# A change to a kernel

A Trainium2 kernel in Tile. Each change is traced through the code before it is run; then its result is given, and at the end why.

## The inputs

From the reference program:

~~~python
D_MODEL = 2048
BATCH = 1
SEQ = 512
DEPTH = 2
CHUNK = 64
QBLOCK = 128
N_A_LAYERS = DEPTH // 2
N_B_LAYERS = DEPTH - N_A_LAYERS
EXPAND = 2
W_A = EXPAND * D_MODEL
POOL_WINDOWS = (2, 4, 8, 16)
N_POOL_GROUPS = len(POOL_WINDOWS)
G_A = W_A // N_POOL_GROUPS
N_HEADS = 16
QK_NOPE = 128
QK_ROPE = 64
QK_HEAD = QK_NOPE + QK_ROPE
V_HEAD = 128
KV_LORA = 512
Q_LORA = 512
W_B = N_HEADS * V_HEAD
ROPE_THETA = 10000.0
EPS = 1e-6
kernel_name = "yoco_pool_mla_gated_hybrid"
_drawn_inputs = setup_inputs
def setup_inputs(seed: int = 0) -> dict:
    key = jax.random.key(seed)
    ks = jax.random.split(key, 24)
    f32 = jnp.float32
    def w(k, shape, fan_in):
        return jax.random.normal(k, shape, f32) * (fan_in ** -0.5)
    def gain(k, shape):
        return 1.0 + 0.02 * jax.random.normal(k, shape, f32)
    x = jax.random.normal(ks[0], (BATCH, SEQ, D_MODEL), f32)
    offsets = jax.random.randint(ks[1], (BATCH,), 0, 64, dtype=jnp.int32) * CHUNK
    positions = (offsets[:, None] + jnp.arange(SEQ, dtype=jnp.int32)[None, :]).astype(jnp.int32)
    return {
        "x": x,
        "positions": positions,
        "a_norm_g": gain(ks[2], (N_A_LAYERS, D_MODEL)),
        "a_w_in": w(ks[3], (N_A_LAYERS, D_MODEL, 2 * W_A), D_MODEL),
        "a_w_group": w(ks[4], (N_A_LAYERS, N_POOL_GROUPS, G_A, G_A), G_A),
        "a_scale": gain(ks[5], (N_A_LAYERS, W_A)),
        "a_w_out": w(ks[6], (N_A_LAYERS, W_A, D_MODEL), W_A),
        "kv_norm_g": gain(ks[7], (D_MODEL,)),
        "kv_w_a": w(ks[8], (D_MODEL, KV_LORA + QK_ROPE), D_MODEL),
        "kv_latent_g": gain(ks[9], (KV_LORA,)),
        "kv_w_b": w(ks[10], (KV_LORA, N_HEADS * (QK_NOPE + V_HEAD)), KV_LORA),
        "k_norm_g": gain(ks[11], (QK_HEAD,)),
        "b_norm_g": gain(ks[12], (N_B_LAYERS, D_MODEL)),
        "b_w_in": w(ks[13], (N_B_LAYERS, D_MODEL, Q_LORA + W_B), D_MODEL),
        "b_q_latent_g": gain(ks[14], (N_B_LAYERS, Q_LORA)),
        "b_w_q_b": w(ks[15], (N_B_LAYERS, Q_LORA, N_HEADS * QK_HEAD), Q_LORA),
        "b_q_norm_g": gain(ks[16], (N_B_LAYERS, QK_HEAD)),
        "b_w_out": w(ks[17], (N_B_LAYERS, W_B, D_MODEL), W_B),
    }
def setup_inputs(seed=0):
    import zlib
    import numpy as np
    out = dict(_drawn_inputs(seed))
    spreads = {}
    factors = {'a_norm_g': 4.149,
     'a_scale': 5.993,
     'kv_norm_g': 8.0,
     'kv_latent_g': 8.0,
     'k_norm_g': 8.0,
     'b_norm_g': 8.0,
     'b_q_latent_g': 8.0,
     'b_q_norm_g': 8.0}
    for name, (base, spread) in spreads.items():
        noise = np.random.default_rng([zlib.crc32(name.encode()), seed]).standard_normal(out[name].shape)
        drawn = base * np.exp(spread * noise) if base else spread * noise
        out[name] = __import__('jax').numpy.asarray(drawn.astype(out[name].dtype))
    for name, factor in factors.items():
        out[name] = (out[name] * factor).astype(out[name].dtype)
    return out
~~~

## The kernel

This version passes the check below. Parts that the changes do not touch are left out, as marked.

~~~python
from contextlib import ExitStack
import concourse.bass as bass
import concourse.tile as tile
from concourse import mybir
from concourse._compat import with_exitstack
F32 = mybir.dt.float32
F32R = mybir.dt.float32r
I32 = mybir.dt.int32
AF = mybir.ActivationFunctionType
ALU = mybir.AluOpType
AX = mybir.AxisListType
P = 128
S = 512
D = 2048
KD = D // P
WA = 4096
NG = 4
WINS = (2, 4, 8, 16)
NH = 16
EPS = 1e-6
PAD = 16
C_GA = 0
C_ASC = C_GA + 16
C_GKV = C_ASC + 32
C_GB = C_GKV + 16
C_GKL = C_GB + 16
C_GQL = C_GKL + 4
C_GKN = C_GQL + 4
C_GQN = C_GKN + 1
C_GKR = C_GQN + 1
C_GQR = C_GKR + 64
C_INV = C_GQR + 64
C_RCNT = C_INV + 32
C_ID = C_RCNT + 16
C_END = C_ID + 128
PREP = "B k0 k1 k2 k3 K q0 q1 T0 T2 q2 T1 q3 T3 T4 S T5".split()
LEAD = 0.421
PACE = 1.091
@with_exitstack
def trunk_kernel(
    ctx: ExitStack,
    tc: tile.TileContext,
    xT: bass.AP,
    pos: bass.AP,
    cst: bass.AP,
    awin: bass.AP,
# ... lines 47 to 49 left out
    wkvr: bass.AP,
    wkvb: bass.AP,
    bwin: bass.AP,
    wqb: bass.AP,
    bwo: bass.AP,
    outT: bass.AP,
):
    nc = tc.nc
    V, A, G, T = nc.vector, nc.scalar, nc.gpsimd, nc.tensor
    const = ctx.enter_context(tc.tile_pool(name="const", bufs=1))
    rpool = ctx.enter_context(tc.tile_pool(name="rpool", bufs=2))
    spool = ctx.enter_context(tc.tile_pool(name="spool", bufs=4))
    dpool = ctx.enter_context(tc.tile_pool(name="dpool", bufs=16, space=bass.MemoryType.DRAM))
    def xt(shape=(P, S), dt=F32):
        return xpool.tile(list(shape), dt, tag="x", name="xt")
    def qt(shape=(P, S)):
        return qpool.tile(list(shape), F32, tag="q", name="qt")
    def at(dt=F32R, shape=(P, S)):
        return apool.tile(list(shape), dt, tag="a", name="at")
    def bt(shape=(P, S), dt=F32R):
        return bpool.tile(list(shape), dt, tag="b", name="bt")
    ca = ExitStack()
    tp = [None]
    def tt_(n=S, dt=F32):
        return tp[0].tile([P, n], dt, tag="t", name="tt_")
    def mm():
        return ps.tile([P, S], F32, tag="mm", name="mm", bufs=3)
    def sc():
        return ps.tile([P, S], F32, tag="sc", name="sc", bufs=2)
    def tr():
        return ps.tile([P, S], F32, tag="tr", name="tr", bufs=2)
    def f(ap):
        return ap.bitcast(F32)
    def dram():
        return dpool.tile([P, S], F32, tag="scr", name="scr", bufs=64)
    cs = const.tile([P, C_END], F32, name="cs")
    nc.scalar.dma_start(cs, cst)
    ident = cs[:, C_ID:C_ID + P]
    ones = const.tile([P, P], F32, name="ones")
    V.memset(ones, 1.0)
    warm = const.tile([P, 1], F32, name="warm")
    A.activation(warm, ones[:, 0:1], AF.Copy, scale=1.0)
    wloads = []
    def load_w(src, n, parts=None):
        raw = wpool.tile([P, S], F32, tag="raw", name="raw")
        if parts is None:
            hi = wpool.tile([P, S], F32R, tag="whi", name="whi", bufs=4)
            lo = wpool.tile([P, S], F32R, tag="wlo", name="wlo", bufs=4)
        else:
            hi, lo = parts(), parts()
        wloads.append(nc.sync.dma_start(raw[:, :n], src).ins)
        A.copy(hi[:, :n], raw[:, :n])
        V.tensor_tensor(lo[:, :n], raw[:, :n], f(hi[:, :n]), ALU.subtract)
        return hi, lo
    def proj(w, nk, xs, m=P, acc=None):
        acc = acc or mm()
        c = S // m if m == P else 4
        for k0 in range(0, nk, c):
            hi, lo = load_w(w[:, k0 * m:(k0 + c) * m], c * m)
            for j in range(c):
                k = k0 + j
                mm3(acc[:m, :], hi[:, j * m:(j + 1) * m], lo[:, j * m:(j + 1) * m], xs[k],
                    k == 0, k == nk - 1)
        return acc
    def mm3(dst, wh, wl, x, first, last):
        xh, xl = x
        T.matmul(dst, wh, xh, start=first, stop=False)
        T.matmul(dst, wh, xl, start=False, stop=False)
        T.matmul(dst, wl, xh, start=False, stop=last)
    def split(src, hi, lo):
        return A.copy(hi, src), V.tensor_tensor(lo, src, f(hi), ALU.subtract)
    def gsplit(src, gcol, hi, lo):
        g = cs[:, gcol:gcol + 1]
        A.activation(hi, src, AF.Copy, scale=g)
        V.scalar_tensor_tensor(lo, src, g, f(hi), ALU.mult, ALU.subtract)
    def rsqrt(v, y, a, n):
        V.tensor_scalar(y.bitcast(I32), v.bitcast(I32), -0.5, float(0x5F3759DF), ALU.mult, ALU.add)
        V.tensor_scalar(v, v, -0.5, None, ALU.mult)
        for _ in range(3):
            V.tensor_tensor(a, y, y, ALU.mult)
            V.tensor_tensor(a, a, v, ALU.mult)
            V.scalar_tensor_tensor(y, a, 1.5, y, ALU.add, ALU.mult)
    def norm_r(acc, n, p=None):
        p = tr() if p is None else p
        T.matmul(p, ones, acc, start=True, stop=True)
        v, a = tt_(), tt_()
        r = rpool.tile([P, S], F32, tag="r", name="r")
        V.tensor_scalar(v, p, 1.0 / n, EPS, ALU.mult, ALU.add)
        rsqrt(v, r, a, S)
        return r
    post = const.tile([P, 4], I32, name="post")
    nc.scalar.dma_start(post, pos)
    tabs = {}
    def rope_tables():
        pf = const.tile([P, 4], F32, name="pf")
        V.tensor_copy(pf, post)
        half_pi = const.tile([P, 1], F32, name="half_pi")
# ... lines 147 to 149 left out
        sn = const.tile([P, 4, 32], F32, name="sn")
        cn = const.tile([P, 4, 32], F32, name="cn")
# ... lines 152 to 163 left out
        A.activation(sn, ang, AF.Sin, scale=0.5)
        A.activation(cn, kk, AF.Sin, bias=half_pi, scale=-0.5)
# ... lines 166 to 169 left out
    def rope_gains(tcos, tsin, gc):
        cos, sin = tabs["cs"]
        g1 = cs[:, gc:gc + 32]
        g2 = cs[:, gc + 32:gc + 64]
        for t in range(4):
            V.tensor_tensor(tcos[:, t, 0:32], cos[:, t, :], g1, ALU.mult)
            V.tensor_tensor(tcos[:, t, 32:64], cos[:, t, :], g2, ALU.mult)
            V.scalar_tensor_tensor(tsin[:, t, 0:32], sin[:, t, :], -1.0, g2, ALU.mult, ALU.mult)
            V.tensor_tensor(tsin[:, t, 32:64], sin[:, t, :], g1, ALU.mult)
    H = 256
    NJ = KD // 2
# ... lines 181 to 192 left out
        prev, off = up, PAD
# ... lines 194 to 208 left out
    with ExitStack() as c1:
        xcp = {j: c1.enter_context(tc.tile_pool(name=f"xcp{j}", bufs=1, **tile_)) for j in (4, 2, 6, 5, 3, 1, 0, 7)}
        w7 = c1.enter_context(tc.tile_pool(name="w7", bufs=2, **tile_))
        ps7 = [c1.enter_context(tc.tile_pool(name=f"ps7{i}", bufs=1, space=bass.MemoryType.PSUM, **tile_))
               for i in range(2)]
        xh, xl = [None] * NJ, [None] * NJ
        def x_load(j):
            c = w7.tile([P, 8, H], F32, tag="raw", name="raw", bufs=3)
            nc.sync.dma_start(c[:, 2:8:5, :], xT[2 * j].rearrange("p (h t) -> p h t", h=2))
            return c
        def x_parts(j, c, hp):
            nc.sync.dma_start(c[:, 0:2, :], xT[2 * j + 1].rearrange("p (h t) -> p h t", h=2))
            hl = xcp[j].tile([P, 2, 7, H], F32R, tag="xc", name="xc")
            h, lo = hl[:, 0], hl[:, 1]
            xh[j], xl[j] = h, lo
            h12 = hp.tile([P, H], F32R, tag="h12", name="h12", bufs=NJ)
            l12 = hp.tile([P, H], F32R, tag="l12", name="l12", bufs=NJ)
            gsplit(c[:, 2, :], C_GA + 2 * j, h[:, 2, :], lo[:, 2, :])
            gsplit(c[:, 7, :], C_GA + 2 * j, h12, l12)
            gsplit(c[:, 0:2, :], C_GA + 2 * j + 1, h[:, 0:2, :], lo[:, 0:2, :])
            return h12, l12
        def x_sums(j, c):
            h, lo = xh[j], xl[j]
            for v, k in ((c[:, 2:8:5, :], 2 * j), (c[:, 0:2, :], 2 * j + 1)):
                A.activation(v, v, AF.Copy, scale=cs[:, C_GA + k:C_GA + k + 1])
            V.tensor_tensor(c[:, 3:5, :], c[:, 1:3, :], c[:, 7:8, :].broadcast_to([P, 2, H]), ALU.subtract)
            V.scalar_tensor_tensor(c[:, 5, :], c[:, 4, :], -1.0, c[:, 1, :], ALU.mult, ALU.subtract)
            V.scalar_tensor_tensor(c[:, 6, :], c[:, 5, :], -1.0, c[:, 0, :], ALU.mult, ALU.subtract)
            A.copy(h[:, 3:7, :], c[:, 3:7, :])
            V.tensor_tensor(lo[:, 3:7, :], c[:, 3:7, :], f(h[:, 3:7, :]), ALU.subtract)
        def w_combos(pair, q):
            c = w7.tile([P, 2, 8, P], F32, tag="raw", name="raw", bufs=3)
# ... lines 241 to 249 left out
            hi = w7.tile([P, 2, 7, P], F32R, tag="hi", name="hi")
            lo = w7.tile([P, 2, 7, P], F32R, tag="lo", name="lo")
# ... lines 252 to 255 left out
        def banks(n):
            return [ps7[n % 2].tile([P, 2, H], F32, tag=f"k{i}", name=f"k{i}") for i in range(4)]
        SEVEN = ((2, 0, 0, 0), (0, 6, 1, 0), (1, 2, 2, 0), (3, 4, 3, 0),
                 (5, 5, 0, 1), (6, 1, 1, 1), (4, 3, 2, 1))
        def seven(ks, w, j):
            hi, lo = w
            for wi, xi, b, h in SEVEN:
                dst = ks[b][:, h, :]
                first, last = j == 0 and h == 0, j == NJ - 1
                T.matmul(dst, hi[:, j % 2, wi, :], xh[j][:, xi, :], start=first, stop=False,
                         skip_group_check=True)
                T.matmul(dst, hi[:, j % 2, wi, :], xl[j][:, xi, :], start=False, stop=False,
                         skip_group_check=True)
                T.matmul(dst, lo[:, j % 2, wi, :], xh[j][:, xi, :], start=False, stop=last,
                         skip_group_check=True)
        def gather(ks, pair):
            e = epool.tile([P, 7, H], F32, tag="e", name="e")
# ... lines 273 to 287 left out
        with ExitStack() as c2:
            hp = c2.enter_context(tc.tile_pool(name="hp", bufs=2, **tile_))
            for j in range(NJ):
# ... lines 291 to 294 left out
                raw = hp.tile([P, 4, 2, P], F32, tag="hraw", name="hraw")
                hi = w7.tile([P, 4, 2, P], F32R, tag="hi", name="hi")
                lo = w7.tile([P, 4, 2, P], F32R, tag="lo", name="lo")
# ... lines 298 to 317 left out
        epool = c1.enter_context(tc.tile_pool(name="epool", bufs=2, **tile_))
        tp[0] = c1.enter_context(tc.tile_pool(name="tpool1", bufs=6, **tile_))
        for o in range(0, 4, 2):
            e = epool.tile([P, 7, H], F32, tag="e", name="e")
# ... lines 322 to 327 left out
        def squares(k):
            e = epool.tile([P, 7, H], F32, tag="e", name="e")
            x = e.rearrange("p a t -> p (a t)")[:, 0:2 * S].rearrange("p (k t) -> p k t", k=2)
            nc.sync.dma_start(x, xT[k:k + 2].rearrange("k p t -> p k t"))
            for i in range(2):
                A.activation(x[:, i, :] if k else sq[i], x[:, i, :], AF.Square)
                if k:
                    V.tensor_tensor(sq[i], sq[i], x[:, i, :], ALU.add)
        for n, pair in enumerate((*range(18, 32), *range(16))):
# ... lines 337 to 343 left out
            if n == 9:
                V.tensor_tensor(sq[0], sq[0], sq[1], ALU.add)
                p = ps7[0].tile([P, 2, H], F32, tag="k3", name="k3").rearrange("p h t -> p (h t)")
                ra[0] = norm_r(sq[0], D, p)
            gather(ks, pair)
    wpool = ctx.enter_context(tc.tile_pool(name="wpool", bufs=3, **tile_))
    apool = ctx.enter_context(tc.tile_pool(name="apool", bufs=32, **tile_))
    bpool = ctx.enter_context(tc.tile_pool(name="bpool", bufs=32, **tile_))
    xpool = ctx.enter_context(tc.tile_pool(name="xpool", bufs=11, **tile_))
    qpool = ctx.enter_context(tc.tile_pool(name="qpool", bufs=5, **tile_))
    tp[0] = ca.enter_context(tc.tile_pool(name="tpool2", bufs=6, **tile_))
    ps = ctx.enter_context(tc.tile_pool(name="ps", bufs=2, space=bass.MemoryType.PSUM, **tile_))
    xr = []
    def pooled_tile(g, o):
        x = tt_()
        if g:
            nc.sync.dma_start(x, raws[g * 8 + o])
        else:
            with tc.issue_after(loads[min(22 + o, 29) * (NJ // 2)]):
                nc.sync.dma_start(x, raws[g * 8 + o])
        if g:
            x = pool_tile(x, g * 8 + o in neg, WINS[g])
        hi, lo = at(), at()
        splits.append(split(x, hi, lo))
        return hi, lo
    def y_tile(g, o, pooled):
        z = tt_()
        nc.sync.dma_start(z, raws[32 + g * 8 + o])
        V.scalar_tensor_tensor(z, z, -1.0 if 32 + g * 8 + o in neg else 1.0, ra[0], ALU.mult, ALU.mult)
        A.activation(z, z, AF.Silu)
        acc2 = proj(awg[g, o], 8, pooled)
        c = C_ASC + g * 8 + o
        V.scalar_tensor_tensor(z, acc2, cs[:, c:c + 1], z, ALU.mult, ALU.mult)
        hi, lo = bt(), bt()
        split(z, hi, lo)
        return hi, lo
# ... lines 380 to 405 left out
    tp[0] = ctx.enter_context(tc.tile_pool(name="tpool3", bufs=7, **tile_))
    xkv, xb, spill = [], [], []
    accs = [tt_(), tt_()]
    for k in range(KD):
        hi, lo = at(), at()
        gsplit(xr[k], C_GKV + k, hi, lo)
        xkv.append((hi, lo))
        hi, lo = bt(), bt()
        gsplit(xr[k], C_GB + k, hi, lo)
        xb.append((hi, lo))
        if k < 2:
            A.activation(accs[k], xr[k], AF.Square)
        else:
            sq = tt_()
            A.activation(sq, xr[k], AF.Square)
            V.tensor_tensor(accs[k % 2], accs[k % 2], sq, ALU.add)
        dsp = dpool.tile([P, S], F32, tag="dsp", name="dsp")
        nc.sync.dma_start(dsp, xr[k])
        spill.append(dsp)
    V.tensor_tensor(accs[0], accs[0], accs[1], ALU.add)
    rb = [None]
    def latent(w, o, xin, dst):
        acc = proj(w, KD, xin)
        if rb[0] is None:
            rb[0] = norm_r(accs[0], D)
        V.tensor_tensor(dst, acc, rb[0], ALU.mult)
    def latent_norm(lat, gcol):
        ac = tt_()
        A.activation(ac, lat[0], AF.Square)
        for o in range(1, 4):
            sq = tt_()
            A.activation(sq, lat[o], AF.Square)
            V.tensor_tensor(ac, ac, sq, ALU.add)
        r = norm_r(ac, 512)
        res = []
        for o in range(4):
            V.scalar_tensor_tensor(lat[o], lat[o], cs[:, gcol + o:gcol + o + 1], r, ALU.mult, ALU.mult)
            hi, lo = at(), at()
            split(lat[o], hi, lo)
            res.append((hi, lo))
        return res
    cl = []
    for o in range(4):
        c = xt()
        latent(wkvc[o], o, xkv, c)
        cl.append(c)
    acc = mm()
    for k0 in range(0, KD, 4):
        raw = wpool.tile([P, S], F32, tag="raw", name="raw")
        wk = wpool.tile([P, S], F32R, tag="whi", name="whi", bufs=4)
        nc.sync.dma_start(raw[:, 0:256], wkvr[:, k0 * 64:(k0 + 4) * 64])
        rv = raw[:, 0:256].rearrange("p (k m) -> p k m", k=4)
        wv = wk.rearrange("p (k m) -> p k m", k=4)
        A.copy(wv[:, :, 0:64], rv)
        V.tensor_tensor(wv[:, :, 64:128], rv, f(wv[:, :, 0:64]), ALU.subtract)
        for j in range(4):
            k = k0 + j
            xh, xl = xkv[k]
            if k:
                T.matmul(acc[0:64, :], wv[:, j, 0:64], xl, start=False, stop=False)
            T.matmul(acc, wv[:, j, :], xh, start=(k == 0), stop=(k == KD - 1))
            if k == 0:
                T.matmul(acc[0:64, :], wv[:, j, 0:64], xl, start=False, stop=False)
    krT = tt_()
    V.tensor_tensor(krT, acc, rb[0], ALU.mult)
    pk = tr()
    for t in range(4):
        T.transpose(pk[:, t * P:(t + 1) * P], krT[:, t * P:(t + 1) * P], ident)
    krb, ktb = tt_(), tt_()
    kr = krb[:, 0:256].rearrange("p (t d) -> p t d", t=4)
    krt = krb[:, 256:512].rearrange("p (t d) -> p t d", t=4)
    tcos = ktb[:, 0:256].rearrange("p (t d) -> p t d", t=4)
    tsin = ktb[:, 256:512].rearrange("p (t d) -> p t d", t=4)
    pkv = pk.rearrange("p (t d) -> p t d", t=4)
    A.copy(kr, pkv[:, :, 0:64])
    V.tensor_tensor(kr, pkv[:, :, 64:128], kr, ALU.add)
    kr2 = const.tile([P, 4], F32, name="kr2")
    for t in range(4):
        junk = spool.tile([P, 192], mybir.dt.bfloat16, tag="junk", name="junk", bufs=2)
        A.activation(junk[:, 0:64], kr[:, t, :], AF.Square, accum_out=kr2[:, t:t + 1])
    rope_gains(tcos, tsin, C_GKR)
    krr = const.tile([P, 4, 64], F32, name="krr")
    V.tensor_tensor(krr, kr, tcos, ALU.mult)
    V.tensor_tensor(krt[:, :, 0:32], kr[:, :, 32:64], tsin[:, :, 0:32], ALU.mult)
    V.tensor_tensor(krt[:, :, 32:64], kr[:, :, 0:32], tsin[:, :, 32:64], ALU.mult)
    V.tensor_tensor(krr, krr, krt, ALU.add)
    qcos = const.tile([P, 4, 64], F32, name="qcos")
    qsin = const.tile([P, 4, 64], F32, name="qsin")
    rope_gains(qcos, qsin, C_GQR)
    cn = latent_norm(cl, C_GKL)
    ql = []
    for o in range(4):
        c = xt()
        latent(bwin[o], o, xb, c)
        ql.append(c)
    qn = latent_norm(ql, C_GQL)
    gates = []
    def gate_unit(o):
        acc = proj(bwin[4 + o], KD, xb)
        z = tt_()
        V.tensor_tensor(z, acc, rb[0], ALU.mult)
        A.activation(z, z, AF.Silu)
        gd = dpool.tile([P, S], F32, tag="gd", name="gd")
        nc.sync.dma_start(gd, z)
        gates.append(gd)
    gqk = const.tile([P, 1], F32, name="gqk")
    V.tensor_tensor(gqk, cs[:, C_GKN:C_GKN + 1], cs[:, C_GQN:C_GQN + 1], ALU.mult)
    SC = 192.0 ** -0.5
    st, gated = {}, {}
    nhg = NH // 2
    def small(n=8, tag="sm", bufs=6):
        return spool.tile([P, n], F32, tag=tag, name=tag, bufs=bufs)
    def hg_begin(hg):
        d = {}
        d["kvw"] = [load_w(wkvb[hg, :, k * 512:(k + 1) * 512], 512) for k in range(4)]
        d["kraw"] = [at(F32, (P, 2, 256)) for _ in range(2)]
        d["qraw"] = [None] * 4
        d["vh"] = [at(F32R, (P, 2, 256)) for _ in range(2)]
        d["vl"] = [at(F32R, (P, 2, 256)) for _ in range(2)]
        d["ssk"] = small(8, "ssk", 2)
        d["ssq"] = small(8, "ssq", 2)
        st[hg] = d
    def kv_unit(hg, t):
        d = st[hg]
        acc = mm()
        tsl = slice(t * P, (t + 1) * P)
        for k in range(4):
            hi, lo = d["kvw"][k]
            ch, cl_ = cn[k]
            T.matmul(acc, ch[:, tsl], hi, start=(k == 0), stop=False)
            T.matmul(acc, cl_[:, tsl], hi, start=False, stop=False)
            T.matmul(acc, ch[:, tsl], lo, start=False, stop=(k == 3))
        a, b = t // 2, t % 2
        A.copy(d["kraw"][a][:, b, :], acc[:, 0:256])
        split(acc[:, 256:512], d["vh"][a][:, b, :], d["vl"][a][:, b, :])
        for h in range(2):
            junk = spool.tile([P, 192], mybir.dt.bfloat16, tag="junk", name="junk", bufs=2)
            A.activation(junk[:, 0:128], d["kraw"][a][:, b, h * P:(h + 1) * P], AF.Square,
                         accum_out=d["ssk"][:, 2 * t + h:2 * t + h + 1])
    def q_unit(hg, t):
        d = st[hg]
        if t == 0:
            d["qw"] = [load_w(wqb[hg, :, k * 384:(k + 1) * 384], 384) for k in range(4)]
        acc = mm()
        tsl = slice(t * P, (t + 1) * P)
        for k in range(4):
            hi, lo = d["qw"][k]
            qh, ql_ = qn[k]
            T.matmul(acc[:, 0:384], qh[:, tsl], hi[:, 0:384], start=(k == 0), stop=False)
            T.matmul(acc[:, 0:384], ql_[:, tsl], hi[:, 0:384], start=False, stop=False)
            T.matmul(acc[:, 0:384], qh[:, tsl], lo[:, 0:384], start=False, stop=(k == 3))
        q = qt((P, 2, 192))
        d["qraw"][t] = q
        A.copy(q.rearrange("p h d -> p (h d)"), acc[:, 0:384])
        for h in range(2):
            junk = spool.tile([P, 192], mybir.dt.bfloat16, tag="junk", name="junk", bufs=2)
            A.activation(junk, q[:, h, :], AF.Square, accum_out=d["ssq"][:, 2 * t + h:2 * t + h + 1])
    def kstats_unit(hg):
        d = st[hg]
        v, a, y = small(8, "sv", 2), small(8, "sa", 2), small(8, "sy", 2)
        for t in range(4):
            V.tensor_scalar(v[:, 2 * t:2 * t + 2], d["ssk"][:, 2 * t:2 * t + 2], kr2[:, t:t + 1], None, ALU.add)
        V.tensor_scalar(v, v, 1.0 / 192, EPS, ALU.mult, ALU.add)
        rsqrt(v, y, a, 8)
        d["krs"] = [tt_(), tt_()]
        for t in range(4):
            for h in range(2):
                c = 2 * t + h
                kk = d["kraw"][t // 2][:, t % 2, h * P:(h + 1) * P]
                V.tensor_scalar(kk, kk, y[:, c:c + 1], None, ALU.mult)
        for t in range(4):
            for h in range(2):
                c = 2 * t + h
                A.activation(d["krs"][h][:, t * P:(t + 1) * P].rearrange("p (a d) -> p a d", a=2),
                             krr[:, t:t + 1, :].broadcast_to([P, 2, 64]), AF.Copy, scale=y[:, c:c + 1])
    def qstats_unit(hg):
        d = st[hg]
        v, a, y = small(8, "qv", 2), small(8, "qa", 2), small(8, "qy", 2)
        V.tensor_scalar(v, d["ssq"], 1.0 / 192, EPS, ALU.mult, ALU.add)
        rsqrt(v, y, a, 8)
        V.tensor_scalar(y, y, SC, None, ALU.mult)
        d["rq"] = y
    def qrot_unit(hg, t):
        d = st[hg]
        if t == 0:
            d["qrot"], d["qt"] = tt_(), tt_()
        q = d["qraw"][t][:, :, 128:192]
        o = d["qrot"][:, t * P:(t + 1) * P].rearrange("p (h d) -> p h d", h=2)
        w = d["qt"][:, t * P:(t + 1) * P].rearrange("p (h d) -> p h d", h=2)
        cb = qcos[:, t:t + 1, :].broadcast_to([P, 2, 64])
        sb = qsin[:, t:t + 1, :].broadcast_to([P, 2, 64])
        G.tensor_tensor(o, q, cb, ALU.mult)
        G.tensor_tensor(w[:, :, 0:32], q[:, :, 32:64], sb[:, :, 0:32], ALU.mult)
        G.tensor_tensor(w[:, :, 32:64], q[:, :, 0:32], sb[:, :, 32:64], ALU.mult)
        G.tensor_tensor(o, o, w, ALU.add)
    def tr_unit(hg, u):
        d = st[hg]
        if u == 2:
            d["kr"] = []
            for h in range(2):
                p = tr()
                for t in range(4):
                    T.transpose(p[:, t * P:(t + 1) * P], d["krs"][h][:, t * P:(t + 1) * P], ident)
                if hg:
                    kh = bt()
                else:
                    kh = xt(dt=F32R) if h else rpool.tile([P, S], F32R, tag="r", name="kr0")
                kl = bt()
                split(p, kh, kl)
                d["kr"].append((kh, kl))
            return
        p = tr()
        for t in range(4):
            if u < 2:
                src = d["kraw"][t // 2][:, t % 2, u * P:(u + 1) * P]
            elif u < 5:
                src = d["qraw"][t][:, u - 3, 0:128]
            else:
                src = d["qrot"][:, t * P:(t + 1) * P]
            T.transpose(p[:, t * P:(t + 1) * P], src, ident)
        if u == 5:
            q0, q1 = bt(), bt()
            for h, q in enumerate((q0, q1)):
                src = p[h * 64:h * 64 + 64, :]
                A.copy(q[0:64, :], src)
                V.tensor_tensor(q[64:128, :], src, f(q[0:64, :]), ALU.subtract)
            d["qr"] = (q0, q1)
            return
        ft = at if hg == 0 and u in (0, 3) else bt
        hi, lo = ft(), ft()
        if u in (3, 4):
            A.activation(hi, p, AF.Copy, scale=gqk)
            V.scalar_tensor_tensor(lo, p, gqk, f(hi), ALU.mult, ALU.subtract)
        else:
            split(p, hi, lo)
        d[("T", u)] = (hi, lo)
    def score_unit(hg, h, i):
        d = st[hg]
        n = (i + 1) * P
        if i == 2:
            gt = d[("G", h)] = bt(dt=F32)
            nc.sync.dma_start(gt, gates[2 * hg + h])
        s = sc()
        kh, kl = d[("T", h)]
        krh, krl = d["kr"][h]
        qh, ql_ = d[("T", 3 + h)]
        qr = d["qr"][h]
        qs = slice(i * P, (i + 1) * P)
        ops = [(qh[:, qs], kh[:, 0:n]), (qh[:, qs], kl[:, 0:n]), (ql_[:, qs], kh[:, 0:n]),
               (qr[:, qs], krh[:, 0:n]), (qr[:, qs], krl[:, 0:n])]
        for j, (l, r) in enumerate(ops):
            T.matmul(s[:, 0:n], l, r, start=(j == 0), stop=(j == 4))
        V.memset(s[0:64, n - 64:n], -1e30)
        nm = small(1, "nm", 4)
        V.tensor_reduce(nm, s[:, 0:n], AX.X, ALU.max)
        rq = d["rq"][:, 2 * i + h:2 * i + h + 1]
        V.scalar_tensor_tensor(nm, nm, -1.0, rq, ALU.mult, ALU.mult)
        pe = tt_()
        sm = small(1, "sm", 4)
        A.activation(pe[:, 0:n], s[:, 0:n], AF.Exp, bias=nm, scale=rq, accum_out=sm)
        V.reciprocal(sm, sm)
        V.tensor_scalar(pe[:, 0:n], pe[:, 0:n], sm, None, ALU.mult)
        d[("P", h, i)] = pe
    def pt_unit(hg, h, i):
        d = st[hg]
        pe = d.pop(("P", h, i))
        p = tr()
        for j in range(i + 1):
            T.transpose(p[:, j * P:(j + 1) * P], pe[:, j * P:(j + 1) * P], ident)
        if i % 2 == 0:
            nj = 1 if i == 0 else 2
            d["pth"] = [xt((P, 2, 256), F32R) for _ in range(nj)]
            d["ptl"] = [xt((P, 2, 256), F32R) for _ in range(nj)]
        c = (i % 2) * P
        for a in range((i + 2) // 2):
            nb = min(2, i + 1 - 2 * a)
            src = p[:, 2 * a * P:(2 * a + nb) * P].rearrange("p (j q) -> p j q", j=nb)
            split(src, d["pth"][a][:, 0:nb, c:c + P], d["ptl"][a][:, 0:nb, c:c + P])
    def pv_unit(hg, h, pr):
        d = st[hg]
        if pr == 0:
            d["ov"] = ps.tile([P, S], F32, tag="ov", name="ov", bufs=1)
        ov = d["ov"]
        js = range(2 * pr + 2)
        for j in js:
            c0 = P if j == 2 * pr + 1 else 0
            dst = ov[:, pr * 256 + c0:pr * 256 + 256]
            ph = d["pth"][j // 2][:, j % 2, c0:256]
            pl = d["ptl"][j // 2][:, j % 2, c0:256]
            vh = d["vh"][j // 2][:, j % 2, h * P:(h + 1) * P]
            vl = d["vl"][j // 2][:, j % 2, h * P:(h + 1) * P]
            last = j == js[-1]
            T.matmul(dst, vh, ph, start=(j == 0), stop=False)
            T.matmul(dst, vh, pl, start=False, stop=False)
            T.matmul(dst, vl, ph, start=False, stop=last)
        if pr == 1:
            gt = d.pop(("G", h))
            V.tensor_tensor(gt, ov, gt, ALU.mult)
            if hg == nhg - 1:
                gated[2 * hg + h] = gt
            else:
                nc.sync.dma_start(gates[2 * hg + h], gt)
    def prep_units(hg):
        def q(t):
            q_unit(hg, t)
            qrot_unit(hg, t)
        f = {"B": lambda: hg_begin(hg), "K": lambda: kstats_unit(hg), "S": lambda: qstats_unit(hg)}
        for t in range(4):
            f[f"k{t}"] = lambda t=t: kv_unit(hg, t)
            f[f"q{t}"] = lambda t=t: q(t)
        for u in range(6):
            f[f"T{u}"] = lambda u=u: tr_unit(hg, u)
        return [f[o] for o in PREP]
    def attn_units(hg):
        seq = [(h, i) for h in range(2) for i in range(4)]
        res = []
        for n in range(len(seq) + 2):
            if n < len(seq):
                res.append(lambda n=n: score_unit(hg, *seq[n]))
            if n >= 2:
                h, i = seq[n - 2]
                res.append(lambda h=h, i=i: pt_unit(hg, h, i))
                if i % 2:
                    res.append(lambda h=h, i=i: pv_unit(hg, h, i // 2))
        return res
    ogs = [None] * NH
    def og_unit(h):
        nt = at if h < 8 else bt
        hi, lo = nt(), nt()
        if h < 14:
            x = tt_()
            nc.sync.dma_start(x, gates[h])
        else:
            x = gated[h]
        split(x, hi, lo)
        ogs[h] = (hi, lo)
    first3 = {}
    def out_unit(o, k0, n):
        if k0 == 0:
            first3[o] = mm() if o < 3 else sc()
        hi, lo = load_w(bwo[o, :, k0 * P:(k0 + n) * P], n * P)
        for j in range(n):
            mm3(first3[o], hi[:, j * P:(j + 1) * P], lo[:, j * P:(j + 1) * P], ogs[k0 + j],
                k0 + j == 0, k0 + j == NH - 1)
    def out_store(o, acc):
        x = xt()
        nc.sync.dma_start(x, spill[o])
        V.tensor_tensor(x, x, acc, ALU.add)
        nc.sync.dma_start(outT[o], x)
    for o in range(12):
        gate_unit(o)
    for u in prep_units(0):
        u()
    for o in range(12, NH):
        gate_unit(o)
    NO = 3
    main, fill, due = [], [], []
    mpos = []
    for hg in range(nhg):
        au = attn_units(hg)
        main += au
        mpos += [hg + x / len(au) * PACE for x in range(len(au))]
        if hg + 1 < nhg:
            fu = prep_units(hg + 1)
        else:
            fu = []
            for k0, n in ((0, 4), (4, 4), (8, 4), (12, 2)):
                fu += [lambda h=h: og_unit(h) for h in range(k0, k0 + n)]
                fu += [lambda o=o, k0=k0, n=n: out_unit(o, k0, n) for o in range(NO)]
        n = len(fu)
        due += [hg + (x + 1) / n - LEAD for x in range(n)]
        fill += fu
    j = 0
    for i, m in enumerate(main):
        while j < len(fill) and due[j] <= mpos[i]:
            fill[j]()
            j += 1
        m()
    for u in fill[j:]:
        u()
    og_unit(14)
    og_unit(15)
    for o in range(NO, NO + 2):
        for k0, n in ((0, 4), (4, 4), (8, 4), (12, 2)):
            out_unit(o, k0, n)
    for o in range(NO + 2):
        out_unit(o, 14, 2)
    for o in range(KD):
        out_store(o, first3[o] if o < NO + 2 else proj(bwo[o], KD, ogs))
def _layout(inp):
    import numpy as np
    def a(n):
        return np.asarray(inp[n])
    def tiles(w, m=P):
        k, n = w.shape
        return np.ascontiguousarray(
            w.reshape(k // P, P, n // m, m).transpose(2, 1, 0, 3)).reshape(n // m, P, -1)
    f32 = np.float32
    d = {}
    d["xT"] = np.ascontiguousarray(a("x")[0].T).reshape(KD, P, S)
    d["pos"] = np.ascontiguousarray(a("positions")[0].reshape(4, P).T)
    inv = (10000.0 ** (-np.arange(0, 64, 2) / 64.0)).astype(f32)
    rc = (1.0 / np.arange(1, 17)).astype(f32)
    def cols(v):
        return v.reshape(-1, P).T
    def rep(v):
        return np.broadcast_to(v[None, :], (P, v.shape[0]))
    kn, qn = a("k_norm_g"), a("b_q_norm_g")[0]
    d["cst"] = np.ascontiguousarray(np.concatenate([
        cols(a("a_norm_g")[0]), cols(a("a_scale")[0]), cols(a("kv_norm_g")), cols(a("b_norm_g")[0]),
        cols(a("kv_latent_g")), cols(a("b_q_latent_g")[0]), cols(kn[:128]), cols(qn[:128]),
        rep(kn[128:]), rep(qn[128:]), rep(inv), rep(rc), np.eye(P, dtype=f32)], axis=1))
    d["awin"] = tiles(a("a_w_in")[0])
    d["awg"] = np.stack([tiles(a("a_w_group")[0, g]) for g in range(NG)])
# ... lines 820 to 824 left out
    kvb = a("kv_w_b").reshape(512, 8, 2, 2, 128).transpose(0, 1, 3, 2, 4).reshape(512, 8 * 512)
    d["wkvb"] = tiles(np.ascontiguousarray(kvb), 512)
    d["bwin"] = tiles(a("b_w_in")[0])
    d["wqb"] = tiles(a("b_w_q_b")[0], 384)
    d["bwo"] = tiles(a("b_w_out")[0])
    return d
def kernel(**inputs):
# ... lines 832 to 834 left out
    arrays = _layout(inputs)
    nc = bacc.Bacc("TRN2", target_bir_lowering=False, num_devices=1)
    args = [nc.dram_tensor(n, v.shape, mybir.dt.from_np(v.dtype), kind="ExternalInput").ap()
            for n, v in arrays.items()]
    args.append(nc.dram_tensor("outT", (KD, P, S), F32, kind="ExternalOutput").ap())
# ... lines 840 to 842 left out
    got = r.results[0]["outT"].reshape(D, S)
    return np.ascontiguousarray(got.T)[None]
~~~

## The check

Each version is built for the chip and then run in the instruction-level simulator with its race detector on. The run must end, and the outputs must be finite and agree with the reference within bounds. A version can fail by a data race, a semaphore race, a deadlock, NaN or inf, wrong values, a read of memory that it has not written, or a refusal by the build. The simulator fills memory that was never written with NaN and refuses most reads of bytes that still belong to an earlier tile. Tile gives a tile its slot at its first write; tiles of one tag take their slots in the order in which the code first writes them, while other ready work may be reordered; a deadlock over slots is found when the kernel is built.

## Change 1, to the kernel above

~~~diff
--- before.py
+++ after.py
@@ -33,9 +33,7 @@
 C_RCNT = C_INV + 32
 C_ID = C_RCNT + 16
 C_END = C_ID + 128
-PREP = "B k0 k1 k2 k3 K q0 q1 T0 T2 q2 T1 q3 T3 T4 S T5".split()
-LEAD = 0.421
-PACE = 1.091
+AHEAD = 1.6
 @with_exitstack
 def trunk_kernel(
     ctx: ExitStack,
@@ -517,7 +515,6 @@
         return spool.tile([P, n], F32, tag=tag, name=tag, bufs=bufs)
     def hg_begin(hg):
         d = {}
-        d["kvw"] = [load_w(wkvb[hg, :, k * 512:(k + 1) * 512], 512) for k in range(4)]
         d["kraw"] = [at(F32, (P, 2, 256)) for _ in range(2)]
         d["qraw"] = [None] * 4
         d["vh"] = [at(F32R, (P, 2, 256)) for _ in range(2)]
@@ -525,41 +522,50 @@
         d["ssk"] = small(8, "ssk", 2)
         d["ssq"] = small(8, "ssq", 2)
         st[hg] = d
-    def kv_unit(hg, t):
-        d = st[hg]
-        acc = mm()
+    def kv_part(hg, t, k, w):
+        if t == 0 and k == 0:
+            hg_begin(hg)
+        d = st[hg]
+        if k == 0:
+            d["acc"] = mm()
+        acc = d["acc"]
         tsl = slice(t * P, (t + 1) * P)
-        for k in range(4):
-            hi, lo = d["kvw"][k]
-            ch, cl_ = cn[k]
-            T.matmul(acc, ch[:, tsl], hi, start=(k == 0), stop=False)
-            T.matmul(acc, cl_[:, tsl], hi, start=False, stop=False)
-            T.matmul(acc, ch[:, tsl], lo, start=False, stop=(k == 3))
-        a, b = t // 2, t % 2
-        A.copy(d["kraw"][a][:, b, :], acc[:, 0:256])
-        split(acc[:, 256:512], d["vh"][a][:, b, :], d["vl"][a][:, b, :])
+        hi, lo = w
+        ch, cl_ = cn[k]
+        T.matmul(acc, ch[:, tsl], hi, start=(k == 0), stop=False)
+        T.matmul(acc, cl_[:, tsl], hi, start=False, stop=False)
+        T.matmul(acc, ch[:, tsl], lo, start=False, stop=(k == 3))
+        if k == 3:
+            a, b = t // 2, t % 2
+            split(acc[:, 256:512], d["vh"][a][:, b, :], d["vl"][a][:, b, :])
+            A.copy(d["kraw"][a][:, b, :], acc[:, 0:256])
+    def kv_squares(hg, t):
+        d = st[hg]
         for h in range(2):
             junk = spool.tile([P, 192], mybir.dt.bfloat16, tag="junk", name="junk", bufs=2)
-            A.activation(junk[:, 0:128], d["kraw"][a][:, b, h * P:(h + 1) * P], AF.Square,
+            A.activation(junk[:, 0:128], d["kraw"][t // 2][:, t % 2, h * P:(h + 1) * P], AF.Square,
                          accum_out=d["ssk"][:, 2 * t + h:2 * t + h + 1])
-    def q_unit(hg, t):
-        d = st[hg]
-        if t == 0:
-            d["qw"] = [load_w(wqb[hg, :, k * 384:(k + 1) * 384], 384) for k in range(4)]
-        acc = mm()
+    def q_part(hg, t, k, w):
+        d = st[hg]
+        if k == 0:
+            d["acc"] = mm()
+        acc = d["acc"]
         tsl = slice(t * P, (t + 1) * P)
-        for k in range(4):
-            hi, lo = d["qw"][k]
-            qh, ql_ = qn[k]
-            T.matmul(acc[:, 0:384], qh[:, tsl], hi[:, 0:384], start=(k == 0), stop=False)
-            T.matmul(acc[:, 0:384], ql_[:, tsl], hi[:, 0:384], start=False, stop=False)
-            T.matmul(acc[:, 0:384], qh[:, tsl], lo[:, 0:384], start=False, stop=(k == 3))
-        q = qt((P, 2, 192))
-        d["qraw"][t] = q
-        A.copy(q.rearrange("p h d -> p (h d)"), acc[:, 0:384])
+        hi, lo = w
+        qh, ql_ = qn[k]
+        T.matmul(acc[:, 0:384], qh[:, tsl], hi[:, 0:384], start=(k == 0), stop=False)
+        T.matmul(acc[:, 0:384], ql_[:, tsl], hi[:, 0:384], start=False, stop=False)
+        T.matmul(acc[:, 0:384], qh[:, tsl], lo[:, 0:384], start=False, stop=(k == 3))
+        if k == 3:
+            q = qt((P, 2, 192))
+            d["qraw"][t] = q
+            A.copy(q.rearrange("p h d -> p (h d)"), acc[:, 0:384])
+            qrot_unit(hg, t)
+    def q_squares(hg, t):
+        d = st[hg]
         for h in range(2):
             junk = spool.tile([P, 192], mybir.dt.bfloat16, tag="junk", name="junk", bufs=2)
-            A.activation(junk, q[:, h, :], AF.Square, accum_out=d["ssq"][:, 2 * t + h:2 * t + h + 1])
+            A.activation(junk, d["qraw"][t][:, h, :], AF.Square, accum_out=d["ssq"][:, 2 * t + h:2 * t + h + 1])
     def kstats_unit(hg):
         d = st[hg]
         v, a, y = small(8, "sv", 2), small(8, "sa", 2), small(8, "sy", 2)
@@ -567,17 +573,20 @@
             V.tensor_scalar(v[:, 2 * t:2 * t + 2], d["ssk"][:, 2 * t:2 * t + 2], kr2[:, t:t + 1], None, ALU.add)
         V.tensor_scalar(v, v, 1.0 / 192, EPS, ALU.mult, ALU.add)
         rsqrt(v, y, a, 8)
-        d["krs"] = [tt_(), tt_()]
+        d["yk"] = y
         for t in range(4):
             for h in range(2):
                 c = 2 * t + h
                 kk = d["kraw"][t // 2][:, t % 2, h * P:(h + 1) * P]
                 V.tensor_scalar(kk, kk, y[:, c:c + 1], None, ALU.mult)
+    def krot_unit(hg, h):
+        d = st[hg]
+        y = d["yk"]
+        d.setdefault("krs", []).append(tt_())
         for t in range(4):
-            for h in range(2):
-                c = 2 * t + h
-                A.activation(d["krs"][h][:, t * P:(t + 1) * P].rearrange("p (a d) -> p a d", a=2),
-                             krr[:, t:t + 1, :].broadcast_to([P, 2, 64]), AF.Copy, scale=y[:, c:c + 1])
+            c = 2 * t + h
+            A.activation(d["krs"][h][:, t * P:(t + 1) * P].rearrange("p (a d) -> p a d", a=2),
+                         krr[:, t:t + 1, :].broadcast_to([P, 2, 64]), AF.Copy, scale=y[:, c:c + 1])
     def qstats_unit(hg):
         d = st[hg]
         v, a, y = small(8, "qv", 2), small(8, "qa", 2), small(8, "qy", 2)
@@ -598,11 +607,11 @@
         G.tensor_tensor(w[:, :, 0:32], q[:, :, 32:64], sb[:, :, 0:32], ALU.mult)
         G.tensor_tensor(w[:, :, 32:64], q[:, :, 0:32], sb[:, :, 32:64], ALU.mult)
         G.tensor_tensor(o, o, w, ALU.add)
-    def tr_unit(hg, u):
+    def tr_unit(hg, u, h2=0):
         d = st[hg]
         if u == 2:
-            d["kr"] = []
-            for h in range(2):
+            d.setdefault("kr", [])
+            for h in (h2,):
                 p = tr()
                 for t in range(4):
                     T.transpose(p[:, t * P:(t + 1) * P], d["krs"][h][:, t * P:(t + 1) * P], ident)
@@ -660,15 +669,22 @@
         V.tensor_reduce(nm, s[:, 0:n], AX.X, ALU.max)
         rq = d["rq"][:, 2 * i + h:2 * i + h + 1]
         V.scalar_tensor_tensor(nm, nm, -1.0, rq, ALU.mult, ALU.mult)
+        d[("P", h, i)] = s, nm, rq
+    def exp_unit(hg, h, i):
+        n = (i + 1) * P
+        s, nm, rq = st[hg][("P", h, i)]
         pe = tt_()
         sm = small(1, "sm", 4)
         A.activation(pe[:, 0:n], s[:, 0:n], AF.Exp, bias=nm, scale=rq, accum_out=sm)
+        st[hg][("P", h, i)] = pe, sm
+    def scale_unit(hg, h, i):
+        pe, sm = st[hg][("P", h, i)]
+        n = (i + 1) * P
         V.reciprocal(sm, sm)
         V.tensor_scalar(pe[:, 0:n], pe[:, 0:n], sm, None, ALU.mult)
-        d[("P", h, i)] = pe
     def pt_unit(hg, h, i):
         d = st[hg]
-        pe = d.pop(("P", h, i))
+        pe, _ = d.pop(("P", h, i))
         p = tr()
         for j in range(i + 1):
             T.transpose(p[:, j * P:(j + 1) * P], pe[:, j * P:(j + 1) * P], ident)
@@ -705,29 +721,30 @@
                 gated[2 * hg + h] = gt
             else:
                 nc.sync.dma_start(gates[2 * hg + h], gt)
-    def prep_units(hg):
-        def q(t):
-            q_unit(hg, t)
-            qrot_unit(hg, t)
-        f = {"B": lambda: hg_begin(hg), "K": lambda: kstats_unit(hg), "S": lambda: qstats_unit(hg)}
-        for t in range(4):
-            f[f"k{t}"] = lambda t=t: kv_unit(hg, t)
-            f[f"q{t}"] = lambda t=t: q(t)
-        for u in range(6):
-            f[f"T{u}"] = lambda u=u: tr_unit(hg, u)
-        return [f[o] for o in PREP]
-    def attn_units(hg):
-        seq = [(h, i) for h in range(2) for i in range(4)]
-        res = []
-        for n in range(len(seq) + 2):
-            if n < len(seq):
-                res.append(lambda n=n: score_unit(hg, *seq[n]))
-            if n >= 2:
-                h, i = seq[n - 2]
-                res.append(lambda h=h, i=i: pt_unit(hg, h, i))
-                if i % 2:
-                    res.append(lambda h=h, i=i: pv_unit(hg, h, i // 2))
-        return res
+    def prep_items(hg, nxt):
+        def piece(us, fn, *a, w=None):
+            return us, w, fn, a
+        def k(t, i):
+            return piece(0.69, kv_part, hg, t, i, w=(wkvb[hg, :, i * 512:(i + 1) * 512], 512))
+        def q(t, i):
+            return piece(0.53, q_part, hg, t, i, w=(wqb[hg, :, i * 384:(i + 1) * 384], 384))
+        def tr_(u, *a):
+            return piece(0.45, tr_unit, hg, u, *a)
+        kq = lambda t: piece(0, kv_squares, hg, t)
+        qq = lambda t: piece(0, q_squares, hg, t)
+        kr = lambda h: piece(0, krot_unit, hg, h)
+        first = [k(0, i) for i in range(4)]
+        for t in range(1, 4):
+            first += [k(t, 0), k(t, 1), kq(t - 1), k(t, 2), k(t, 3)]
+        first += [q(0, 0), q(0, 1), kq(3), q(0, 2), q(0, 3), piece(0, kstats_unit, hg),
+                  q(1, 0), q(1, 1), qq(0), q(1, 2), q(1, 3), kr(0), tr_(0), qq(1), tr_(1),
+                  q(2, 0), q(2, 1), kr(1), q(2, 2), tr_(2, 0), q(2, 3), tr_(2, 1),
+                  q(3, 0), qq(2), q(3, 1), q(3, 2), q(3, 3)]
+        last = [qq(3), piece(0, qstats_unit, hg), tr_(3), nxt[2:3], tr_(4), nxt[3:4], tr_(5)]
+        flat = []
+        for x in last:
+            flat += x if isinstance(x, list) else [x]
+        return first + nxt[:2] + flat + nxt[4:]
     ogs = [None] * NH
     def og_unit(h):
         nt = at if h < 8 else bt
@@ -752,37 +769,111 @@
         nc.sync.dma_start(x, spill[o])
         V.tensor_tensor(x, x, acc, ALU.add)
         nc.sync.dma_start(outT[o], x)
-    for o in range(12):
+    def gate_part(o, k, w):
+        if k == 0:
+            st["gate"] = mm()
+        acc = st["gate"]
+        hi, lo = w
+        for j in range(4):
+            mm3(acc, hi[:, j * P:(j + 1) * P], lo[:, j * P:(j + 1) * P], xb[4 * k + j], k + j == 0, k == 3 and j == 3)
+        if k == 3:
+            z = tt_()
+            V.tensor_tensor(z, acc, rb[0], ALU.mult)
+            A.activation(z, z, AF.Silu)
+            gd = dpool.tile([P, S], F32, tag="gd", name="gd")
+            nc.sync.dma_start(gd, z)
+            gates.append(gd)
+    def gate_items(o):
+        return [(2.73, (bwin[4 + o][:, k * S:(k + 1) * S], S), gate_part, (o, k)) for k in range(4)]
+    def out_part(o, k0, n, w):
+        if k0 == 0:
+            first3[o] = mm()
+        hi, lo = w
+        for j in range(n):
+            mm3(first3[o], hi[:, j * P:(j + 1) * P], lo[:, j * P:(j + 1) * P], ogs[k0 + j], k0 + j == 0, False)
+    NO = 3
+    tail = []
+    for k0, n in ((0, 4), (4, 4), (8, 4), (12, 2)):
+        tail += [(0, None, og_unit, (h,)) for h in range(k0, k0 + n)]
+        tail += [(0.69 * n, (bwo[o, :, k0 * P:(k0 + n) * P], n * P), out_part, (o, k0, n)) for o in range(NO)]
+    for o in range(13):
         gate_unit(o)
-    for u in prep_units(0):
-        u()
-    for o in range(12, NH):
-        gate_unit(o)
-    NO = 3
-    main, fill, due = [], [], []
-    mpos = []
-    for hg in range(nhg):
-        au = attn_units(hg)
-        main += au
-        mpos += [hg + x / len(au) * PACE for x in range(len(au))]
-        if hg + 1 < nhg:
-            fu = prep_units(hg + 1)
-        else:
-            fu = []
-            for k0, n in ((0, 4), (4, 4), (8, 4), (12, 2)):
-                fu += [lambda h=h: og_unit(h) for h in range(k0, k0 + n)]
-                fu += [lambda o=o, k0=k0, n=n: out_unit(o, k0, n) for o in range(NO)]
-        n = len(fu)
-        due += [hg + (x + 1) / n - LEAD for x in range(n)]
-        fill += fu
-    j = 0
-    for i, m in enumerate(main):
-        while j < len(fill) and due[j] <= mpos[i]:
-            fill[j]()
-            j += 1
-        m()
-    for u in fill[j:]:
-        u()
+    fill = tail
+    for hg in reversed(range(1, nhg)):
+        fill = prep_items(hg, fill)
+    fill = gate_items(13) + prep_items(0, gate_items(14) + gate_items(15) + fill)
+    keys, last = [], {}
+    for n, (_, w, fn, a) in enumerate(fill):
+        if w is not None:
+            key = (fn, a[0], a[2]) if fn in (kv_part, q_part) else (fn,) + a
+            if key not in last:
+                keys.append((key, w))
+            last[key] = n
+    due, use = {}, {}
+    for n, (_, w, fn, a) in enumerate(fill):
+        if w is not None:
+            use.setdefault((fn, a[0], a[2]) if fn in (kv_part, q_part) else (fn,) + a, n)
+    for m, (key, w) in enumerate(keys):
+        n = last[keys[m - 4][0]] if m >= 4 else -1
+        assert n < use[key]
+        due.setdefault(n, []).append((key, w))
+    parts = {}
+    def split_due(n):
+        for key, w in due.get(n, ()):
+            parts[key] = load_w(*w)
+    block = nc.cur_bb.bb.instructions
+    begin = len(block)
+    split_due(-1)
+    pos, done = 0, 0.0
+    def fill_to(us):
+        nonlocal pos, done
+        while pos < len(fill) and done + fill[pos][0] / 2 <= us:
+            t, w, fn, a = fill[pos]
+            if w is None:
+                fn(*a)
+            else:
+                key = (fn, a[0], a[2]) if fn in (kv_part, q_part) else (fn,) + a
+                fn(*a, parts[key])
+            split_due(pos)
+            done += t
+            pos += 1
+    base, c = [], 0.0
+    for t, _, fn, a in fill:
+        c += t
+        if fn is tr_unit and a[1] == 5:
+            base.append(c + AHEAD)
+    base.append(c)
+    SLOT, MAIN = 12.2 / 8, (0.99, 2.0, 1.09, 2.03)
+    fill_to(base[0])
+    seq = [(hg, h, i) for hg in range(nhg) for h in range(2) for i in range(4)]
+    for m in range(len(seq) + 2):
+        now = seq[m] if m < len(seq) else None
+        if now:
+            hg, h, i = now
+            each = (base[hg + 1] - base[hg]) / 8
+            at_ = base[hg] + each * (4 * h + i) + sum(SLOT - MAIN[j] for j in range(i))
+            share = each + SLOT - MAIN[i]
+            score_unit(*now)
+        if m >= 2 and seq[m - 2][2] % 2:
+            pv_unit(*seq[m - 2][:2], seq[m - 2][2] // 2)
+        if now:
+            fill_to(at_ + share * 0.35)
+            exp_unit(*now)
+        if 1 <= m <= len(seq):
+            pt_unit(*seq[m - 1])
+        if now:
+            fill_to(at_ + share * 0.7)
+            scale_unit(*now)
+            fill_to(at_ + share)
+    fill_to(c + 99)
+    prev = {}
+    for ins in block[begin:]:
+        e = ins.engine
+        if e in (mybir.EngineType.PE, mybir.EngineType.Activation, mybir.EngineType.DVE):
+            if e in prev:
+                tc.add_manual_dep(ins, prev[e].name, mybir.DependencyInfo(
+                    mybir.DependencyClass.NoSync, mybir.DependencyReason.DATA), reason="order of the pieces")
+            prev[e] = ins
     og_unit(14)
     og_unit(15)
     for o in range(NO, NO + 2):
~~~

### Trace

1. Hunks in order.
 - Constants: `PREP`, `LEAD`, `PACE` go, `AHEAD = 1.6` comes.
 - `hg_begin`: the `kvw` loads go (tags `raw`, `whi`, `wlo`).
 - `kv_unit`/`q_unit` become `kv_part`/`q_part` per k, with `d["acc"] = mm()`; squares are split out.
 - `kstats_unit` stores `d["yk"]`; `krot_unit` allocates one `tt_` per head.
 - `tr_unit` gains `h2` (tags `tr`, `b`, `r`, `x`).
 - `score_unit` is cut into score, `exp_unit`, `scale_unit` (tags `sc`, `t`, `sm`, `nm`).
 - `prep_items` builds lists; `attn_units` goes.
 - Driver: `gate_part`, `out_part`, load-ahead of four weight pieces, `fill_to`, and a chain of `tc.add_manual_dep` over PE, Activation and DVE.

2. Accumulation in the parts. `kv_part` t=0: k=0 takes `mm()` and `start=(k == 0)`; k=3 has the stop. In the list of `prep_items` only `kv_squares(0)` stands between k(1,1) and k(1,2), and it does not touch `d["acc"]`. `gate_part` uses `k + j == 0`: over k=0..3, j=0..3 that is true only at (0,0). It reads `xb[4 * k + j]` with weights `[:, k * S:(k + 1) * S]`, 512 columns, four tiles of 128. `out_part` never stops; `out_unit(o, 14, 2)` stops at index 15. The last write completes each sum.

3. Weight ring, four `whi` and four `wlo`. Is a weight replaced while still needed? For kv the key is `(kv_part, hg, k)` and its `last` is at t=3. Key m loads after the last use of key m-4. So q piece 0 loads after k(3,0), and q(0,0) comes later, as `assert n < use[key]` demands. Four keys are live at once, which matches the buffers.

4. Attention order. m=3: `score_unit(hg,0,3)`, then `pv_unit(hg,0,0)` for seq[1], then `pt_unit` of seq[2]. `pt_unit` i=2 replaces `d["pth"]` only after `pv_unit` pr=0 has read it. `exp_unit` stores `(pe, sm)`, `scale_unit` reads it, and the next m's `pt_unit` pops it. The last trips m=64 and 65 issue pt of seq[63], then pv pr=1. Each key has its writer first.

5. Does `score_unit` for hg run before T5 of that hg? `base[hg]` is the cost after T5 plus 1.6. Four slots sum `SLOT - MAIN[j]` to 6.10 - 6.11 = -0.01, so the previous `fill_to` reaches `base[hg]` less about 0.01, well over T5. The new `og_unit(12)` reads `gates[12]`, which the pv of hg 6 stores. It stands 24.84 us after T5 of hg 7, while that pv is emitted at m=57, about 3.4 us after `base[7]`. The read follows the store.

6. The `b` pool, `bufs=32`. The k loop before the latents does `hi, lo = bt(), bt()` and `xb.append((hi, lo))` for `KD` = 16, so 32 tiles: every slot. Each stays owned until its last reader, and the last readers of `xb` are the gate matmuls. The driver issues gates 0..12, then `fill = gate_items(13) + prep_items(0, gate_items(14) + gate_items(15) + fill)`.

7. Where do gates 14 and 15 land? `prep_items` returns `first + nxt[:2] + flat + nxt[4:]`. `first` for hg 0 ends in `tr_(0)`, `tr_(1)`, `tr_(2, 0)`, `tr_(2, 1)` and q(3,*). Only after all of `first` come the first two pieces of gate 14; gate 15 follows in `nxt[4:]`.

8. Which tiles does `tr_unit` take at hg 0? `ft = at if hg == 0 and u in (0, 3) else bt`. u=0 takes `a` tiles. u=1 takes `hi, lo = bt(), bt()`, and `split(p, hi, lo)` makes their first write with `A.copy(hi, p)`. That write needs a `b` slot. All 32 hold `xb`, and even `xb[0]` is read by gate 15 part 0, much later. u=2 also takes `kl = bt()`.

9. Did the earlier version face the same shortage? Yes: T1 of `prep_units(0)` stood before gates 12..15. There nothing pinned the engines, so ready gate work could be scheduled past the waiting copy, and the slots came free. The question is whether that escape survives.

10. The new closing loop walks `block[begin:]` and, for each PE, Activation and DVE instruction, adds `tc.add_manual_dep(ins, prev[e].name, ...)` with "order of the pieces". Each engine then follows trace order from the first fill piece on. `begin` is taken before `split_due(-1)`, so `tr_(1)` and gates 13..15 are all inside.

11. The cycle, followed by hand. The Activation copy of T1 waits for a `b` slot. The slot of `xb[0]` waits for the PE matmul of gate 15, k=0. That matmul reads weights made by `load_w`, whose `A.copy(hi[:, :n], raw[:, :n])` is issued after the last use of gate 14, k=0 (key m-4). That point follows `tr_(1)` in the trace, so the copy is chained behind T1's copy on Activation. The loop closes: T1 copy, slot, gate 15 matmul, gate 15 weight copy, T1 copy. Other `xb` tiles are freed no earlier, since gate 15 reads all sixteen pairs.

12. Could another pool or tile relieve it? Tag `b` belongs only to `bpool`, and `qn`/`cn` live in `apool`. `xb` is not rewritten anywhere. No `b` slot is free without gate 15.

13. Remaining places. `tt_` has 7 slots: before T3 there are `qrot`, `qt`, `krs` twice and a gate's `z`, so it fits. In the steady state two hgs take 14 `b` tiles each plus gate tiles, at most about 30 of 32. PSUM tags keep their buffer counts. `G.tensor_tensor` still reads SBUF only.

14. Weighing. The arithmetic and the read/write order hold. What breaks is the engine order chain combined with a full `b` pool at hg 0; it is met while slots are being assigned, on every schedule that honours the chain. The remaining doubt is whether `nc.cur_bb.bb.instructions` is a live list, since an empty slice would leave engines unpinned. The printed lines are written as though it is live. The forecast is a deadlock found at build.

Verdict before the run: it deadlocks (chance of passing: 17 in 100).

### Result

The version deadlocked.

~~~text
DeadlockException: Deadlock detected!
Tile raw_14377 (needed by I-14380, InstDMACopy from kernel.py::98) is waiting for a slot of tag 'raw' (without tag= or offset=, a tile's tag is its name) of pool 'wpool' (bufs=3); all of that tag's slots are held by raw_14340, raw_14353, raw_14362.
Tile bt_14290 (needed by I-14292, InstTensorCopy from kernel.py::118) is waiting for a slot of tag 'b' of pool 'bpool' (bufs=32); all of that tag's slots are held by bt_11940, bt_11941, bt_11951, bt_11952, bt_11962, bt_11963, bt_11975, bt_11976, bt_11988, bt_11989, bt_12001, bt_12002, bt_12014, bt_12015, bt_12027, bt_12028, bt_12040, bt_12041, bt_12053, bt_12054, bt_12066, bt_12067, bt_12079, bt_12080, bt_12092, bt_12093, bt_12105, bt_12106, bt_12118, bt_12119, bt_12131, bt_12132.
If the tiles on a line above must be live at the same time, raise bufs= for their tag or give some of them another tag.
  line 931, in kernel: with tile.TileContext(nc, schedule_with_timeline_sim=True) as tc:
~~~

## Trying a fix

Step 11 found it. `bt_14290`, first written by copy `I-14292` in `split`, finds tag `b`'s 32 slots held by `bt_11940` to `bt_12132`, the `xb` tiles. `raw_14377` queues behind `raw_14340`, `raw_14353`, `raw_14362`. Gates 14 and 15 must precede `tr_(1)`.

~~~diff
--- before.py
+++ after.py
@@ -802,5 +802,5 @@
     for hg in reversed(range(1, nhg)):
         fill = prep_items(hg, fill)
-    fill = gate_items(13) + prep_items(0, gate_items(14) + gate_items(15) + fill)
+    fill = gate_items(13) + gate_items(14) + gate_items(15) + prep_items(0, fill)
     keys, last = [], {}
     for n, (_, w, fn, a) in enumerate(fill):
~~~

The last readers of `xb` now precede the first `bt()` of `tr_unit`, so the engine chain runs with slot release. Head group 1 starts inside group 0's `last`: `apool` then needs at most 16 + 10 + 6 = 32 tiles, exactly its count. Tag `t` peaks at 6 of 7. The load ring still meets its assertion. The tight `a` count and a hidden fault in the chained attention order remain as risks; passing is likely. Chance of passing: 84 in 100.

The patched version passed the check.

The pass confirms that the `b` shortage and the stall behind it are gone. Nothing ran on a chip, and the slot peaks were not reported. The patch cures the fault, giving up gates 14 and 15 as fill around group 0's `last` and attention. "must precede `tr_(1)`" is too strong: once part 0 of gates 13, 14 and 15 has run, `xb[0]` to `xb[3]` have no reader left and eight slots are free, four more than `tr_(1)`, `tr_(2, 0)` and `tr_(2, 1)` take. Nor does group 1 start "inside group 0's `last`": `first + nxt[:2] + flat` begins it before.

## Why change 1 failed

A tile needs a free slot at its first write; that comes from the task's slot rule and from the message. Under a fixed engine order, the last reader of some held tile, and all that feeds it, has to be able to run without the write that waits. A reader on another engine may be traced later, but here the weight copy that feeds gate 15 is chained behind that write on Activation. The old kernel also issued T1 before gates 12 to 15, but had no such chain, so ready gate work could go first.

On a chip. The build stops while the instructions are being ordered, so no program exists and nothing reaches a chip.

The trace in hindsight. The forecast was right, by the right cause. Steps 8, 10 and 11 decided it.

Step 5 is false in "that pv is emitted at m=57": head 12 is hg 6, h=0, so its last pv follows seq[51] and is emitted at m=53, before `base[7]`. m=57 stores `gates[13]`. Its "about 3.4 us after `base[7]`" is also short: the `fill_to` that ends m=56 goes to `base[7]` plus `each` (27.38 / 8 = 3.42) plus `SLOT - MAIN[0]` (0.535), about 3.96 us. The conclusion, that the store precedes the read, still stands.

Step 14's doubt about `nc.cur_bb.bb.instructions` is likely settled: with an empty slice the chain would not exist. Step 13's `b` total was an estimate; the patched version's pass shows that the later head groups get their slots. Step 9's escape in the old kernel was inferred, though that kernel passed.

To carry over. When a change pins engines to trace order, check for each full pool that the last readers of enough held tiles, and the weight loads and copies feeding them, depend neither on the first write that needs one of those slots nor on anything queued behind it on a pinned engine. Tracing them before that write is one way to make sure.
